# A change to a kernel

A Trainium2 kernel in Tile. Each change is traced through the code before it is run; then its result is given, and at the end why.

## The inputs

From the reference program:

~~~python
D_MODEL = 1024
BATCH = 1
SEQ = 512
DEPTH = 1
DEC_BATCH = 1
DEC_SEQ = 64
PAST_LEN = 128
CHUNK = 64
Q_BLOCK = 128
ROPE_THETA = 10000.0
NORM_EPS = 1e-6
NEG_INF = -1e30
MIX_WIDTH = D_MODEL
DIFF_HEADS = 4
DIFF_HEAD_DIM = 64
DIFF_WIDTH = DIFF_HEADS * 2 * DIFF_HEAD_DIM
MLA_HEADS = 4
MLA_Q_LORA = 256
MLA_KV_LORA = 128
MLA_NOPE = 128
MLA_ROPE = 64
MLA_V = 128
MLA_WIDTH = MLA_HEADS * MLA_V
MLA_SCALE = (MLA_NOPE + MLA_ROPE) ** -0.5
OFF_DQ = 0
OFF_DK = OFF_DQ + DIFF_WIDTH
OFF_DV = OFF_DK + DIFF_WIDTH
OFF_CQ = OFF_DV + DIFF_WIDTH
OFF_CKV = OFF_CQ + MLA_Q_LORA
OFF_KR = OFF_CKV + MLA_KV_LORA
IN_COLS = OFF_KR + MLA_ROPE
D_FF = 2816
CONV_W = 3
kernel_name = "hymba_diff_mla_convffn_stream_step"
_drawn_inputs = setup_inputs
def setup_inputs(seed: int = 0) -> dict:
    key = jax.random.key(seed)
    ks = jax.random.split(key, 32)
    f32 = jnp.float32
    def nrm(k, shape, scale=1.0):
        return jax.random.normal(k, shape, f32) * scale
    def gain(k, shape):
        return 1.0 + 0.05 * jax.random.normal(k, shape, f32)
    return {
        "x_prompt": nrm(ks[0], (BATCH, SEQ, D_MODEL)),
        "x_sample": nrm(ks[1], (DEC_BATCH, DEC_SEQ, D_MODEL)),
        "cache_diff_k": nrm(ks[2], (DEPTH, DEC_BATCH, PAST_LEN, DIFF_HEADS, 2, DIFF_HEAD_DIM)),
        "cache_diff_v": nrm(ks[3], (DEPTH, DEC_BATCH, PAST_LEN, DIFF_HEADS, 2 * DIFF_HEAD_DIM)),
        "cache_mla_ckv": nrm(ks[4], (DEPTH, DEC_BATCH, PAST_LEN, MLA_KV_LORA)),
        "cache_mla_krope": nrm(ks[5], (DEPTH, DEC_BATCH, PAST_LEN, MLA_ROPE)),
        "state_conv": nrm(ks[6], (DEPTH, DEC_BATCH, CONV_W - 1, D_FF)),
        "g_attn": gain(ks[7], (DEPTH, D_MODEL)),
        "w_in": nrm(ks[8], (DEPTH, D_MODEL, IN_COLS), D_MODEL ** -0.5),
        "lambda_q1": nrm(ks[9], (DEPTH, DIFF_HEAD_DIM), 0.1),
        "lambda_k1": nrm(ks[10], (DEPTH, DIFF_HEAD_DIM), 0.1),
        "lambda_q2": nrm(ks[11], (DEPTH, DIFF_HEAD_DIM), 0.1),
        "lambda_k2": nrm(ks[12], (DEPTH, DIFF_HEAD_DIM), 0.1),
        "g_diff_sub": gain(ks[13], (DEPTH, 2 * DIFF_HEAD_DIM)),
        "g_q_lora": gain(ks[14], (DEPTH, MLA_Q_LORA)),
        "w_q_b": nrm(ks[15], (DEPTH, MLA_Q_LORA, MLA_HEADS * (MLA_NOPE + MLA_ROPE)), MLA_Q_LORA ** -0.5),
        "g_kv_lora": gain(ks[16], (DEPTH, MLA_KV_LORA)),
        "w_kv_b": nrm(ks[17], (DEPTH, MLA_KV_LORA, MLA_HEADS * (MLA_NOPE + MLA_V)), MLA_KV_LORA ** -0.5),
        "w_out": nrm(ks[18], (DEPTH, MIX_WIDTH, D_MODEL), MIX_WIDTH ** -0.5),
        "g_ffn": gain(ks[19], (DEPTH, D_MODEL)),
        "w_up": nrm(ks[20], (DEPTH, D_MODEL, 2 * D_FF), D_MODEL ** -0.5),
        "w_conv": nrm(ks[21], (DEPTH, CONV_W, D_FF), CONV_W ** -0.5),
        "b_conv": nrm(ks[22], (DEPTH, D_FF), 0.01),
        "w_down": nrm(ks[23], (DEPTH, D_FF, D_MODEL), D_FF ** -0.5),
        "g_final": gain(ks[24], (D_MODEL,)),
    }
def setup_inputs(seed=0):
    import zlib
    import numpy as np
    out = dict(_drawn_inputs(seed))
    spreads = {}
    factors = {'lambda_q1': 18.539,
     'lambda_k1': 36.357,
     'g_q_lora': 8.0,
     'b_conv': 8.0,
     'lambda_q2': 8.0,
     'lambda_k2': 8.0}
    for name, (base, spread) in spreads.items():
        noise = np.random.default_rng([zlib.crc32(name.encode()), seed]).standard_normal(out[name].shape)
        drawn = base * np.exp(spread * noise) if base else spread * noise
        out[name] = __import__('jax').numpy.asarray(drawn.astype(out[name].dtype))
    for name, factor in factors.items():
        out[name] = (out[name] * factor).astype(out[name].dtype)
    return out
~~~

## The kernel

This version passes the check below.

~~~python
import math
from contextlib import ExitStack
import numpy as np
import concourse.bacc as bacc
import concourse.bass as bass
import concourse.tile as tile
from concourse import mybir
from concourse._compat import with_exitstack
from concourse.bass_utils import run_bass_kernel_spmd
F32 = mybir.dt.float32
F32R = mybir.dt.float32r
AF = mybir.ActivationFunctionType
ALU = mybir.AluOpType
AX = mybir.AxisListType
P = 128
D = 1024
KD = D // P
SEQ = 512
DEC = 64
PAST = 128
T = SEQ + DEC
TK = SEQ + PAST + DEC
HEADS = 4
DFF = 2816
NJ = DFF // P
CHUNK = 64
EPS = 1e-6
NEG = -1e30
LAM0 = 0.8 - 0.6 * math.exp(0.0)
MSCALE = 192.0 ** -0.5
DSCALE = 64.0 ** -0.5
GRP = ((0, 256), (256, 320))
SEGS = (4, 4, 4, 3, 3, 4)
V_GA, V_GF, V_GO = 0, 8, 16
V_GQ, V_GKV, V_GS = 24, 26, 27
V_CW, V_CB, V_ST = 28, 94, 116
V_LAM = 160
V_N = 160 + 256
@with_exitstack
def stream_step(ctx: ExitStack, tc: tile.TileContext, i, o):
    nc = tc.nc
    sb = ctx.enter_context(tc.tile_pool(name="sb", bufs=1))
    ps = ctx.enter_context(tc.tile_pool(name="ps", bufs=1, space=bass.MemoryType.PSUM))
    PS_BUFS = {"acc": 2, "S": 4, "T": 1, "O": 1}
    def psum(tag, name):
        return ps.tile([P, 512], F32, tag=tag, bufs=PS_BUFS[tag], name=name)
    def tmp(name, shape=(P, 580), tag="t", bufs=4, dt=F32):
        return sb.tile(list(shape), dt, tag=tag, bufs=bufs, name=name)
    def small(name, n, tag="sm"):
        return sb.tile([P, n], F32, tag=tag, bufs=16 if tag == "sm" else 8, name=name)
    def tt(out, a, b, op, eng=None):
        (eng or nc.vector).tensor_tensor(out=out, in0=a, in1=b, op=op)
    def stt(out, a, s, b, op0, op1):
        nc.vector.scalar_tensor_tensor(out=out, in0=a, scalar=s, in1=b, op0=op0, op1=op1)
    def split(hi, lo, src, eng=None):
        nc.scalar.copy(out=hi, in_=src)
        tt(lo, src, hi.bitcast(F32), ALU.subtract, eng)
    class Weights:
        def __init__(self, src, n, name):
            self.raw = sb.tile([P, 1024], F32, tag="wraw", bufs=3, name=name + "r")
            nc.sync.dma_start(out=self.raw[:, :n], in_=src)
            self.n = n
            self.name = name
            self.hi = self.lo = None
        def split(self, eng=None):
            n = self.n
            self.hi = sb.tile([P, 1024], F32R, tag="whi", bufs=4, name=self.name + "h")
            self.lo = sb.tile([P, 1024], F32R, tag="wlo", bufs=4, name=self.name + "l")
            split(self.hi[:, :n], self.lo[:, :n], self.raw[:, :n], eng)
            return self
    def mm3(out, w, wcols, x, xcols, k, first, last):
        wh, wl = w.hi[:, wcols], w.lo[:, wcols]
        xh, xl = x[0][k][:, xcols], x[1][k][:, xcols]
        nc.tensor.matmul(out, lhsT=wh, rhs=xh, start=first, stop=False)
        nc.tensor.matmul(out, lhsT=wh, rhs=xl, start=False, stop=False)
        nc.tensor.matmul(out, lhsT=wl, rhs=xh, start=False, stop=last)
    def gemm(out, w, woff, x, ks, xcols, m=P):
        for n, k in enumerate(ks):
            mm3(out, w, slice(woff + n * m, woff + (n + 1) * m), x, xcols, k,
                n == 0, n == len(ks) - 1)
    def quarters(name, dt=F32R):
        tiles = [sb.tile([P, 4, T], dt, tag="X", bufs=4, name=f"{name}{n}") for n in range(2)]
        return [tiles[k // 4][:, k % 4] for k in range(KD)], tiles
    vec = sb.tile([P, V_N], F32, tag="vec", name="vec")
    nc.sync.dma_start(out=vec, in_=i["vec"])
    ident = sb.tile([P, P], F32, tag="ident", name="ident")
    ones = sb.tile([P, P], F32, tag="ones", name="ones")
    mhalf = sb.tile([P, 1], F32, tag="mhalf", name="mhalf")
    nc.vector.memset(ones, 1.0)
    nc.vector.memset(mhalf, -0.5)
    def rsqrt_small(out, ms):
        tt(out, ms, mhalf[:ms.shape[0]].broadcast_to(list(ms.shape)), ALU.pow, nc.gpsimd)
    def norm_cols(sqs, cn, n, tag="acc", out=None):
        nt = (cn + P - 1) // P
        pc = psum(tag, "ncol")
        for t in range(nt):
            w = min(P, cn - t * P)
            for m, sq in enumerate(sqs):
                nc.tensor.matmul(pc[:w, t:t + 1], lhsT=sq[:, t * P:t * P + w], rhs=ones[:, 0:1],
                                 start=(m == 0), stop=(m == len(sqs) - 1))
        return norm_tail(pc, cn, n, out)
    def norm_tail(pc, cn, n, out=None):
        nt = (cn + P - 1) // P
        full = cn // P
        ms = small("ms", nt, "sn")
        if full < nt:
            nc.gpsimd.memset(ms[:, full:nt], 1.0)
            nc.vector.tensor_scalar(out=ms[:cn - full * P, full:nt], in0=pc[:cn - full * P, full:nt],
                                    scalar1=1.0 / n, scalar2=EPS, op0=ALU.mult, op1=ALU.add)
        nc.vector.tensor_scalar(out=ms[:, :full], in0=pc[:, :full], scalar1=1.0 / n, scalar2=EPS,
                                op0=ALU.mult, op1=ALU.add)
        rc = out if out is not None else small("rc", nt, "sn")
        rsqrt_small(rc[:, :nt], ms)
        return rc
    def spread(rc, c0, cn, tag="acc"):
        nt = (cn + P - 1) // P
        diag = tmp("diag", (P, 3, P), tag="ob", bufs=3)
        tt(diag[:, :nt, :], ident.unsqueeze(1).broadcast_to([P, nt, P]),
           rc[:, c0 // P:c0 // P + nt].unsqueeze(2).broadcast_to([P, nt, P]), ALU.mult)
        pb = psum(tag, "rbc")
        nc.tensor.matmul(pb[:, :cn], lhsT=ones, rhs=diag.rearrange("p a b -> p (a b)")[:, :cn],
                         start=True, stop=True)
        return pb
    warm = small("warm", 1)
    nc.scalar.activation(out=warm, in_=ones[:, 0:1], func=AF.Exp)
    (xh, xht), (xl, xlt) = quarters("xh"), quarters("xl")
    X = (xh, xl)
    xraw = sb.tile([P, KD, T], F32, tag="X3", name="xraw")
    w_k = []
    for k in range(KD):
        nc.sync.dma_start(out=xraw[:, k, :], in_=i["xT"][:, k, :])
        if k in (0, 3):
            w_k.append(Weights(i["w_in"][len(w_k)], 1024, f"wk{k}"))
    w_q = [Weights(i["w_in"][2], 1024, "wq0")]
    nc.sync.dma_start(out=ident, in_=i["ident"])
    sqt = sb.tile([P, KD, T], F32, tag="M", bufs=2, name="sqt")
    for k in range(KD):
        g = vec[:, V_GA + k:V_GA + k + 1]
        nc.scalar.activation(out=xh[k], in_=xraw[:, k, :], func=AF.Copy, scale=g)
        stt(xl[k], xraw[:, k, :], g, xh[k].bitcast(F32), ALU.mult, ALU.subtract)
        if k in (0, 3):
            w_k[k // 3].split()
        if k % 2 == 0:
            nc.scalar.activation(out=sqt[:, k, :], in_=xraw[:, k, :], func=AF.Square)
        else:
            tt(sqt[:, k, :], xraw[:, k, :], xraw[:, k, :], ALU.mult, nc.gpsimd)
            tt(sqt[:, k - 1, :], sqt[:, k - 1, :], sqt[:, k, :], ALU.add)
    cs = []
    for name in ("cos", "sin"):
        raw = tmp(name)
        nc.sync.dma_start(out=raw[:, :T], in_=i[name])
        cs.append(raw)
    w_q[0].split()
    w_q.append(Weights(i["w_in"][3], 1024, "wq1").split(nc.gpsimd))
    r_col = sb.tile([P, 5], F32, tag="rcol", name="r_col")
    norm_cols([sqt[:, k, :] for k in range(0, KD, 2)], T, D, "O", r_col)
    r_bc = sb.tile([P, T], F32, tag="r", name="r_bc")
    tabs = [tmp(name + "r", tag="rtab", bufs=2) for name in ("cos", "sin")]
    for c0, cn in GRP:
        pb = spread(r_col, c0, cn, "S")
        for n in range(2):
            tt(tabs[n][:, c0:c0 + cn], cs[n][:, c0:c0 + cn], pb[:, :cn], ALU.mult)
        nc.scalar.copy(out=r_bc[:, c0:c0 + cn], in_=pb[:, :cn])
    lv = vec[:, V_LAM:V_LAM + 256].rearrange("p (a b d) -> p a b d", a=2, b=2)
    lprod = tmp("lprod", (P, 2, 64), tag="rd", bufs=2)
    tt(lprod, lv[:, :, 0, :], lv[:, :, 1, :], ALU.mult)
    lsum = small("lsum", 2)
    nc.vector.tensor_reduce(out=lsum, in_=lprod, axis=AX.X, op=ALU.add)
    lexp = small("lexp", 2)
    nc.scalar.activation(out=lexp, in_=lsum, func=AF.Exp)
    nlam = sb.tile([P, 1], F32, tag="nlam", name="nlam")
    tt(nlam, lexp[:, 1:2], lexp[:, 0:1], ALU.subtract)
    nc.vector.tensor_scalar(out=nlam, in0=nlam, scalar1=-LAM0, scalar2=None, op0=ALU.add)
    gsub = sb.tile([P, 1], F32, tag="gsub", name="gsub")
    nc.vector.tensor_scalar(out=gsub, in0=vec[:, V_GS:V_GS + 1], scalar1=1.0 - LAM0, scalar2=None,
                            op0=ALU.mult)
    qkT = sb.tile([P, HEADS, T + TK], F32, tag="X3", name="qkT")
    qT = qkT[:, :, :T]
    kT = qkT[:, :, T:]
    vd = sb.tile([P, 6, 512], F32, tag="vd", name="vd")
    nc.sync.dma_start(out=kT[:, :, SEQ:SEQ + PAST], in_=i["c_dk"])
    nc.sync.dma_start(out=vd[:, 4, :], in_=i["c_dv"])
    def rope_evac(pa, c0, cn, ctab, stab, scale):
        out = []
        for tab in (ctab, stab):
            pr = tmp("pr", (P, 320), tag="rp", bufs=4)
            if scale is None:
                tt(pr[:, :cn], pa[:, :cn], tab[:, c0:c0 + cn], ALU.mult)
            else:
                stt(pr[:, :cn], pa[:, :cn], scale, tab[:, c0:c0 + cn], ALU.mult, ALU.mult)
            out.append(pr)
        return out
    def rope_pair(ws, x, ks, ctab, stab, stA, stB, scale, tags=("acc", "acc")):
        for g, (c0, cn) in enumerate(GRP):
            prods = []
            for n in range(2):
                acc = psum(tags[g], f"rp{n}")
                gemm(acc[:, :cn], ws[n], 0 if ws[0] is not ws[1] else n * len(ks) * P, x, ks,
                     slice(c0, c0 + cn))
                prods.append(rope_evac(acc, c0, cn, ctab, stab, scale))
            (ac, as_), (bc, bs) = prods
            tt(stA[:, c0:c0 + cn], ac[:, :cn], bs[:, :cn], ALU.subtract)
            tt(stB[:, c0:c0 + cn], bc[:, :cn], as_[:, :cn], ALU.add)
    def qk_pair(ws, pair, is_k, tags=("acc", "acc")):
        st = [tmp(f"st{n}") for n in range(2)]
        rope_pair(ws, X, range(KD), tabs[0], tabs[1], st[0], st[1], None if is_k else DSCALE, tags)
        for n in range(2):
            for hm in range(4):
                h, m = 2 * pair + hm // 2, hm % 2
                rows = slice(64 * m + 32 * n, 64 * m + 32 * n + 32)
                src = st[n][32 * hm:32 * hm + 32, :]
                if is_k:
                    nc.sync.dma_start(out=kT[rows, h, 0:SEQ], in_=src[:, 0:SEQ])
                    nc.sync.dma_start(out=kT[rows, h, SEQ + PAST:TK], in_=src[:, SEQ:T])
                else:
                    nc.sync.dma_start(out=qT[rows, h, :], in_=src[:, :T])
            if is_k:
                nc.sync.dma_start(out=o["kd"][2 * pair + n], in_=st[n][:, :T])
    def load_pair(idx):
        return [Weights(i["w_in"][idx + n], 1024, f"wi{idx + n}").split() for n in range(2)]
    qk_pair(w_k, 0, True, ("acc", "S"))
    qk_pair(w_q, 0, False, ("T", "acc"))
    lat = sb.tile([P, 2 * (2 * T + TK)], F32R, tag="M", bufs=2, name="lat")
    cq = lat[:, :4 * T].rearrange("p (s k t) -> p s k t", s=2, k=2)
    ckv = lat[:, 4 * T:].rearrange("p (s t) -> p s t", s=2)
    CQ = tuple([cq[:, n, k] for k in range(2)] for n in range(2))
    def latent(ws, n, gcol, outs, store):
        raws = []
        for w in ws:
            c = tmp("lc")
            for c0, cn in GRP:
                acc = psum("acc", "lacc")
                gemm(acc[:, :cn], w, 0, X, range(KD), slice(c0, c0 + cn))
                tt(c[:, c0:c0 + cn], acc[:, :cn], r_bc[:, c0:c0 + cn], ALU.mult)
            raws.append(c)
        for c0, cn in GRP:
            sqs = []
            for m, c in enumerate(raws):
                sq = tmp("lsq", (P, 320), tag="rp", bufs=4)
                nc.scalar.activation(out=sq[:, :cn], in_=c[:, c0:c0 + cn], func=AF.Square)
                sqs.append(sq)
            pb = spread(norm_cols(sqs, cn, n, "O"), 0, cn, "O")
            for m, c in enumerate(raws):
                stt(c[:, c0:c0 + cn], c[:, c0:c0 + cn], vec[:, gcol + m:gcol + m + 1], pb[:, :cn],
                    ALU.mult, ALU.mult)
        for m, c in enumerate(raws):
            for hi, lo, src in outs(m, c):
                split(hi, lo, src)
            if store is not None:
                nc.sync.dma_start(out=store, in_=c[:, :T])
    latent([Weights(i["w_in"][8 + n], 1024, f"wcq{n}").split() for n in range(2)], 256, V_GQ,
           lambda m, c: [(cq[:, 0, m, :], cq[:, 1, m, :], c[:, :T])], None)
    latent([Weights(i["w_in"][10], 1024, "wckv").split()], 128, V_GKV,
           lambda m, c: [(ckv[:, 0, 0:SEQ], ckv[:, 1, 0:SEQ], c[:, 0:SEQ]),
                         (ckv[:, 0, SEQ + PAST:TK], ckv[:, 1, SEQ + PAST:TK], c[:, SEQ:T])], o["ckv"])
    cc = tmp("cc", (P, P), tag="rd", bufs=2)
    nc.sync.dma_start(out=cc, in_=i["c_ckv"])
    split(ckv[:, 0, SEQ:SEQ + PAST], ckv[:, 1, SEQ:SEQ + PAST], cc)
    wv = [Weights(i["w_v"][n], 1024, f"wv{n}").split() for n in range(4)]
    xs = sb.tile([P, KD, P], F32R, tag="xs", name="xs")
    for n in range(2):
        nc.vector.tensor_copy(out=xs[:, 4 * n:4 * n + 4, 0:DEC], in_=xht[n][:, :, SEQ:T])
        nc.vector.tensor_copy(out=xs[:, 4 * n:4 * n + 4, DEC:P], in_=xlt[n][:, :, SEQ:T])
    for t in range(5):
        acc = psum("acc", "pv")
        for k in range(KD):
            wh = wv[k // 2].hi[:, (k % 2) * 512:(k % 2) * 512 + 512]
            wl = wv[k // 2].lo[:, (k % 2) * 512:(k % 2) * 512 + 512]
            a = xs[:, k, :] if t == 4 else xh[k][:, t * P:(t + 1) * P]
            nc.tensor.matmul(acc, lhsT=a, rhs=wh, start=(k == 0), stop=False)
            nc.tensor.matmul(acc, lhsT=a, rhs=wl, start=False, stop=(t == 4 and k == KD - 1))
            if t < 4:
                nc.tensor.matmul(acc, lhsT=xl[k][:, t * P:(t + 1) * P], rhs=wh, start=False,
                                 stop=(k == KD - 1))
        if t < 4:
            nc.scalar.activation(out=vd[:, t, :], in_=acc, func=AF.Copy, scale=r_col[:, t:t + 1])
        else:
            dst = vd[:DEC, 5, :]
            nc.scalar.copy(out=dst, in_=acc[DEC:P])
            tt(dst, dst, acc[:DEC], ALU.add)
            nc.scalar.activation(out=dst, in_=dst, func=AF.Copy, scale=r_col[:DEC, 4:5])
    nc.sync.dma_start(out=o["vp"], in_=vd[:, 0:4, :])
    nc.sync.dma_start(out=o["vs"], in_=vd[:DEC, 5, :])
    mixd = sb.tile([P, 2, HEADS, T], F32R, tag="M", bufs=2, name="mixd")
    def softmax(S, nk, masked, sums, name):
        m = sums.shape[1]
        Sv = S[:, :m * nk].rearrange("p (m k) -> p m k", m=m)
        if masked:
            nc.vector.memset(Sv[0:64, :, nk - 64:nk], NEG)
        nmax = small("nmax", 2)
        nc.vector.tensor_reduce(out=nmax[:, :m], in_=Sv, axis=AX.X, op=ALU.max, negate=True)
        ps_ = []
        for n in range(m):
            p = sb.tile([P, 512], F32, tag="P", bufs=4, name=name)
            nc.scalar.activation(out=p[:, :nk], in_=Sv[:, n], func=AF.Exp, bias=nmax[:, n:n + 1],
                                 accum_out=sums[:, n:n + 1])
            ps_.append(p)
        return ps_
    def transposed(a, nk, name):
        pt_ps = psum("T", "tp")
        pt = sb.tile([P, 512], F32, tag="PT", bufs=3, name=name)
        nb = (nk + P - 1) // P
        for n in range(nb):
            w = min(P, nk - n * P)
            nc.tensor.transpose(out=pt_ps[:w, n * P:n * P + P], in_=a[:, n * P:n * P + w],
                                identity=ident)
        full = nk // P * P
        nc.scalar.copy(out=pt[:, :full], in_=pt_ps[:, :full])
        if full < nk:
            nc.scalar.copy(out=pt[:nk - full, full:full + P], in_=pt_ps[:nk - full, full:full + P])
        return pt
    def diff_probs(score, nk, masked, sums):
        pr = []
        for m in range(2):
            S = psum("S", "S")
            score(S[:, :nk], m)
            pr += softmax(S, nk, masked, sums[:, m:m + 1], "p")
        p0, p1 = pr
        c1 = small("c1", 2)
        nc.vector.reciprocal(out=c1[:, 0:1], in_=sums[:, 1:2])
        stt(c1[:, 1:2], sums[:, 0:1], nlam, c1[:, 0:1], ALU.mult, ALU.mult)
        stt(p0[:, :nk], p1[:, :nk], c1[:, 1:2], p0[:, :nk], ALU.mult, ALU.add)
        return transposed(p0, nk, "aT")
    def diff_block(h, b, sums):
        nk = P * (b + 1)
        def score(S, m):
            nc.tensor.matmul(S, lhsT=qT[64 * m:64 * m + 64, h, b * P:(b + 1) * P],
                             rhs=kT[64 * m:64 * m + 64, h, 0:nk], start=True, stop=True)
        return diff_probs(score, nk, True, sums)
    def diff_sample(pair, sums):
        nk = PAST + DEC
        def score(S, m):
            for e in range(2):
                h = 2 * pair + e
                nc.tensor.matmul(S[64 * e:64 * e + 64], lhsT=qT[64 * m:64 * m + 64, h, SEQ:T],
                                 rhs=kT[64 * m:64 * m + 64, h, SEQ:TK], start=True, stop=True)
        return diff_probs(score, nk, False, sums)
    def av_block(O, ocols, v, h, b, pt):
        for n in range(b + 1):
            nc.tensor.matmul(O[:, ocols], lhsT=v[:, n, h * P:(h + 1) * P], rhs=pt[:, n * P:(n + 1) * P],
                             start=(n == 0), stop=(n == b))
    def av_sample(O, ocols, v, h, pt):
        e = h % 2
        nc.tensor.matmul(O[:, ocols], lhsT=v[:, 4, h * P:(h + 1) * P], rhs=pt[:, 64 * e:64 * e + 64],
                         start=True, stop=False)
        nc.tensor.matmul(O[:, ocols], lhsT=v[:DEC, 5, h * P:(h + 1) * P],
                         rhs=pt[:DEC, P + 64 * e:P + 64 * e + 64], start=False, stop=True)
    def diff_norm(O, n, sums, store):
        width = n * P
        ss = small("oss", n)
        for c in range(n):
            sq = tmp("osq", (P, P), tag="rd", bufs=2)
            nc.scalar.activation(out=sq, in_=O[:, c * P:(c + 1) * P], func=AF.Square,
                                 accum_out=ss[:, c:c + 1])
        ms = small("oms", n)
        s0 = sums[:, :, 0]
        stt(ms, s0, EPS, s0, ALU.mult, ALU.mult)
        stt(ms, ss, 1.0 / P, ms, ALU.mult, ALU.add)
        rn = small("orn", n)
        rsqrt_small(rn, ms)
        ob = sb.tile([P, 512], F32, tag="PT", bufs=3, name="ob")
        tt(ob[:, :width].rearrange("p (a b) -> p a b", b=P), O[:, :width].rearrange("p (a b) -> p a b", b=P),
           rn.unsqueeze(2).broadcast_to([P, n, P]), ALU.mult)
        ot = psum("T", "ot")
        for c in range(n):
            nc.tensor.transpose(out=ot[:, c * P:(c + 1) * P], in_=ob[:, c * P:(c + 1) * P], identity=ident)
        for hi, lo, cols in store:
            nc.scalar.activation(out=hi, in_=ot[:, cols], func=AF.Copy, scale=gsub)
            stt(lo, ot[:, cols], gsub, hi.bitcast(F32), ALU.mult, ALU.subtract)
    def av_tokens(O, orow, ocols, pts, n):
        for m, (lhsT, rhs) in enumerate(pts):
            nc.tensor.matmul(O[orow, ocols], lhsT=lhsT, rhs=rhs, start=(m == 0), stop=(m == n - 1))
    def diff_head(h):
        O = psum("O", "O")
        hc = slice(h * P, (h + 1) * P)
        sums = sb.tile([P, 4, 2], F32, tag="sums", bufs=3, name="sums")
        for b in range(4):
            pt = diff_block(h, b, sums[:, b])
            av_tokens(O, slice(0, P), slice(b * P, b * P + P),
                      [(pt[:, n * P:(n + 1) * P], vd[:, n, hc]) for n in range(b + 1)], b + 1)
        diff_norm(O, 4, sums, [(mixd[:, 0, h, 0:SEQ], mixd[:, 1, h, 0:SEQ], slice(0, SEQ))])
    def diff_pair(pair):
        diff_head(2 * pair)
        diff_head(2 * pair + 1)
        sums = sb.tile([P, 1, 2], F32, tag="sums", bufs=3, name="ssums")
        pt = diff_sample(pair, sums[:, 0])
        O = psum("O", "Os")
        for e in range(2):
            h = 2 * pair + e
            hc = slice(h * P, (h + 1) * P)
            av_tokens(O, slice(64 * e, 64 * e + 64), slice(0, P),
                      [(pt[:, 64 * e:64 * e + 64], vd[:, 4, hc]),
                       (pt[:DEC, P + 64 * e:P + 64 * e + 64], vd[:DEC, 5, hc])], 2)
        diff_norm(O, 1, sums, [(mixd[:, 0, 2 * pair + e, SEQ:T], mixd[:, 1, 2 * pair + e, SEQ:T],
                          slice(64 * e, 64 * e + 64)) for e in range(2)])
    diff_pair(0)
    qk_pair(load_pair(4), 1, True)
    qk_pair(load_pair(6), 1, False)
    wkr = Weights(i["w_kr"], 512, "wkr").split()
    krr = tmp("krr")
    for c0, cn in GRP:
        acc = psum("acc", "kracc")
        gemm(acc[:DEC, :cn], wkr, 0, X, range(KD), slice(c0, c0 + cn), m=DEC)
        nc.scalar.copy(out=krr[:DEC, c0:c0 + cn], in_=acc[:DEC, :cn])
    qn = sb.tile([P, HEADS, T], F32, tag="X", bufs=4, name="qn")
    qr = sb.tile([P, HEADS * T], F32R, tag="X", bufs=4, name="qr")
    qrp = qr[:, :HEADS * SEQ].rearrange("p (h t) -> p h t", h=HEADS)
    qrs = qr[:, HEADS * SEQ:]
    kr = sb.tile([P, 2, TK], F32R, tag="X", bufs=4, name="kr")
    knp = sb.tile([P, HEADS, SEQ], F32, tag="X", bufs=4, name="knp")
    kns = sb.tile([P, HEADS, PAST + DEC], F32, tag="kns", name="kns")
    krs = tmp("krs")
    nc.sync.dma_start(out=krs[0:32, :T], in_=krr[32:64, :T])
    nc.sync.dma_start(out=krs[32:64, :T], in_=krr[0:32, :T])
    ck, sk = tabs[0], tabs[1]
    kro = tmp("kro")
    tt(kro[:DEC, :T], krr[:DEC, :T], ck[:DEC, :T], ALU.mult)
    tt(krs[:DEC, :T], krs[:DEC, :T], sk[:DEC, :T], ALU.mult)
    tt(kro[0:32, :T], kro[0:32, :T], krs[0:32, :T], ALU.subtract)
    tt(kro[32:64, :T], kro[32:64, :T], krs[32:64, :T], ALU.add)
    nc.sync.dma_start(out=o["kr"], in_=kro[:DEC, :T])
    krd = tmp("krd", (P, TK), tag="krd", bufs=1)
    for e in range(2):
        rows = slice(64 * e, 64 * e + 64)
        nc.sync.dma_start(out=krd[rows, 0:SEQ], in_=kro[:DEC, 0:SEQ])
        nc.sync.dma_start(out=krd[rows, SEQ + PAST:TK], in_=kro[:DEC, SEQ:T])
        nc.sync.dma_start(out=krd[rows, SEQ:SEQ + PAST], in_=i["c_kr"])
    nc.scalar.copy(out=kr[:, 0, :], in_=krd)
    tt(kr[:DEC, 1, :], krd[:DEC], kr.bitcast(F32)[:DEC, 0, :], ALU.subtract)
    diff_pair(1)
    mtab = []
    for name in ("cos", "sin"):
        raw = tmp(name)
        nc.sync.dma_start(out=raw[:, :T], in_=i[name])
        mtab.append(raw)
    wr = Weights(i["w_qb"][:, 1024:], 512, "wqr").split()
    st = [tmp(f"qst{n}") for n in range(2)]
    rope_pair([wr, wr], CQ, range(2), mtab[0], mtab[1], st[0], st[1], MSCALE)
    for h in range(HEADS):
        qd = tmp("qd")
        for e in range(4):
            nc.sync.dma_start(out=qd[32 * e:32 * e + 32, :T], in_=st[e % 2][32 * h:32 * h + 32, :T])
        for dst, src in ((qrp[:, h, :], qd[:, :SEQ]), (qrs[:, h * DEC:(h + 1) * DEC], qd[:, SEQ:T])):
            nc.scalar.copy(out=dst, in_=src)
            tt(dst[DEC:P], src[DEC:P], dst.bitcast(F32)[DEC:P], ALU.subtract)
    wn = Weights(i["w_qb"][:, 0:1024], 1024, "wqn").split()
    for h in range(HEADS):
        for c0, cn in GRP:
            acc = psum("acc", "qnacc")
            gemm(acc[:, :cn], wn, h * 256, CQ, range(2), slice(c0, c0 + cn))
            nc.scalar.activation(out=qn[:, h, c0:c0 + cn], in_=acc[:, :cn], func=AF.Copy, scale=MSCALE)
    wkv = Weights(i["w_kvb"], 1024, "wkv").split()
    CK = ([ckv[:, 0]], [ckv[:, 1]])
    for h in range(HEADS):
        for c0, cn, dst in ((0, 256, knp), (256, 256, knp), (SEQ, PAST + DEC, kns)):
            acc = psum("acc", "knacc")
            gemm(acc[:, :cn], wkv, h * P, CK, range(1), slice(c0, c0 + cn))
            nc.scalar.copy(out=dst[:, h, c0 % SEQ:c0 % SEQ + cn], in_=acc[:, :cn])
    vm = sb.tile([P, 6, 512], F32, tag="vd", name="vm")
    for t in range(6):
        m = P if t < 5 else DEC
        a, b = ckv[:, 0, t * P:t * P + m], ckv[:, 1, t * P:t * P + m]
        acc = psum("acc", "vmacc")
        nc.tensor.matmul(acc[:m], lhsT=a, rhs=wkv.hi[:, 512:], start=True, stop=False)
        nc.tensor.matmul(acc[:m], lhsT=a, rhs=wkv.lo[:, 512:], start=False, stop=False)
        nc.tensor.matmul(acc[:m], lhsT=b, rhs=wkv.hi[:, 512:], start=False, stop=True)
        nc.scalar.copy(out=vm[:m, t, :], in_=acc[:m])
    SCALE_ENG = nc.vector
    mixm = sb.tile([P, 2, HEADS, T], F32R, tag="M", bufs=2, name="mixm")
    def mla_scores(S, h, b):
        nk = P * (b + 1)
        q = slice(b * P, b * P + P)
        nc.tensor.matmul(S[:, :nk], lhsT=qn[:, h, q], rhs=knp[:, h, :nk], start=True, stop=False)
        nc.tensor.matmul(S[:, :nk], lhsT=qrp[:, h, q], rhs=kr[:, 0, :nk], start=False, stop=False)
        nc.tensor.matmul(S[:, :nk], lhsT=qrp[:DEC, h, q], rhs=kr[:DEC, 1, :nk], start=False, stop=True)
    def mla_sample_scores(S, h):
        nk = PAST + DEC
        nc.tensor.matmul(S[:, :nk], lhsT=qrs[:, h * DEC:h * DEC + P], rhs=kr[:, 0, SEQ:TK], start=True, stop=False)
        nc.tensor.matmul(S[:, :nk], lhsT=qrs[:DEC, h * DEC:h * DEC + P], rhs=kr[:DEC, 1, SEQ:TK],
                         start=False, stop=False)
        for e in range(2):
            nc.tensor.matmul(S[64 * e:64 * e + 64, :nk], lhsT=qn[:, h + e, SEQ:T], rhs=kns[:, h + e, :],
                             start=False, stop=True)
    def mla_probs(S, nk, b):
        sums = small("msum", 1)
        p, = softmax(S, nk, b is not None, sums, "p")
        rs = small("mrs", 1)
        nc.vector.reciprocal(out=rs, in_=sums)
        SCALE_ENG.tensor_scalar(out=p[:, :nk], in0=p[:, :nk], scalar1=rs, scalar2=1.0, op0=ALU.mult,
                                op1=ALU.mult)
        return transposed(p, nk, "pT")
    def mla_group(grp):
        c0, cn = GRP[grp]
        sampleT = None
        for h in range(HEADS):
            O = psum("O", "Om")
            for n, b in enumerate((2 * grp, 2 * grp + 1)):
                nk = P * (b + 1)
                S = psum("S", "Sm")
                mla_scores(S, h, b)
                av_block(O, slice(n * P, n * P + P), vm, h, b, mla_probs(S, nk, b))
            if grp == 1:
                if h % 2 == 0:
                    S = psum("S", "Sms")
                    mla_sample_scores(S, h)
                    sampleT = mla_probs(S, PAST + DEC, None)
                av_sample(O, slice(256, 320), vm, h, sampleT)
            ob = tmp("omb", (P, 320), tag="ob", bufs=3)
            nc.scalar.copy(out=ob[:, :cn], in_=O[:, :cn])
            split(mixm[:, 0, h, c0:c0 + cn], mixm[:, 1, h, c0:c0 + cn], ob[:, :cn])
    mla_group(0)
    mla_group(1)
    x1 = sb.tile([P, KD, T], F32, tag="X3", name="x1")
    nc.sync.dma_start(out=x1, in_=i["xT"])
    H2 = (quarters("h2h")[0], quarters("h2l")[0])
    def out_gemm(w, half, seg, x, ks, grp, f, tag="acc"):
        c0, cn = GRP[grp]
        acc = psum(tag, "yacc")
        gemm(acc[:, :cn], w, half, x, ks, slice(c0, c0 + cn))
        dst = x1[:, f, c0:c0 + cn]
        tt(dst, dst, acc[:, :cn], ALU.add)
    class Norm:
        def __init__(self, grp, name):
            self.c0, self.cn = GRP[grp]
            self.acc = tmp(name, (P, 320), tag="rtab", bufs=2)
            self.n = 0
        def add(self, f):
            src = x1[:, f, self.c0:self.c0 + self.cn]
            acc = self.acc[:, :self.cn]
            if self.n == 0:
                nc.scalar.activation(out=acc, in_=src, func=AF.Square)
            else:
                sq = tmp("nsq", (P, 320), tag="rd", bufs=2)
                nc.scalar.activation(out=sq[:, :self.cn], in_=src, func=AF.Square)
                tt(acc, acc, sq[:, :self.cn], ALU.add, nc.vector if f == 7 else nc.gpsimd)
            self.n += 1
        def finish(self):
            return spread(norm_cols([self.acc], self.cn, D, "O"), 0, self.cn, "O")
    MD = tuple([mixd[:, n, k] for k in range(HEADS)] for n in range(2))
    MM = tuple([mixm[:, n, k] for k in range(HEADS)] for n in range(2))
    for fp in range(4):
        w = Weights(i["w_out"][0, fp], 1024, f"wo{fp}").split()
        for e in range(2):
            for grp in range(2):
                out_gemm(w, e * 512, 0, MD, range(4), grp, 2 * fp + e)
    wo = [Weights(i["w_out"][1, fp], 1024, f"wp{fp}").split() for fp in range(4)]
    for grp in range(2):
        c0, cn = GRP[grp]
        nrm = Norm(grp, f"n2{grp}")
        for f in range(8):
            out_gemm(wo[f // 2], (f % 2) * 512, 1, MM, range(4), grp, f, ("acc", "S")[grp])
            nrm.add(f)
        rn = nrm.finish()
        for k in range(KD):
            t = tmp("h2t", (P, 320), tag="rp", bufs=4)
            stt(t[:, :cn], x1[:, k, c0:c0 + cn], vec[:, V_GF + k:V_GF + k + 1], rn[:, :cn],
                ALU.mult, ALU.mult)
            split(H2[0][k][:, c0:c0 + cn], H2[1][k][:, c0:c0 + cn], t[:, :cn])
    cst = sb.tile([P, NJ, 4], F32, tag="cst", name="cst")
    zero = sb.tile([P, 2], F32, tag="zero", name="zero")
    nc.vector.memset(zero, 0.0)
    UP_TAGS = ("acc", "S")
    def up(j, act, slot):
        wg = Weights(i["w_up"][NJ + j], 1024, f"wg{j}").split()
        wu = Weights(i["w_up"][j], 1024, f"wu{j}").split()
        G = tmp("G", tag="rtab", bufs=2)
        nc.gpsimd.tensor_copy(out=G[:, 0:2], in_=zero)
        nc.gpsimd.tensor_copy(out=G[:, 514:516], in_=vec[:, V_ST + 2 * j:V_ST + 2 * j + 2])
        us = []
        for n, (c0, cn) in enumerate(GRP):
            acc = psum(("acc", "S")[n], "gacc")
            gemm(acc[:, :cn], wg, 0, H2, range(KD), slice(c0, c0 + cn))
            if n == 0:
                nc.scalar.copy(out=G[:, 2:258], in_=acc[:, :256])
            else:
                nc.scalar.copy(out=G[:, 258:514], in_=acc[:, :256])
                nc.scalar.copy(out=G[:, 516:580], in_=acc[:, 256:320])
        for n, (c0, cn) in enumerate(GRP):
            acc = psum(("acc", "S")[n], "uacc")
            gemm(acc[:, :cn], wu, 0, H2, range(KD), slice(c0, c0 + cn))
            us.append(acc)
        nc.gpsimd.tensor_copy(out=cst[:, j, 0:2], in_=G[:, 512:514])
        nc.gpsimd.tensor_copy(out=cst[:, j, 2:4], in_=G[:, 578:580])
        cw = [vec[:, V_CW + 3 * j + n:V_CW + 3 * j + n + 1] for n in range(3)]
        cb = vec[:, V_CB + j:V_CB + j + 1]
        c = tmp("conv", tag="t", bufs=4)
        nc.vector.tensor_scalar(out=c[:, :578], in0=G[:, 0:578], scalar1=cw[0], scalar2=cb,
                                op0=ALU.mult, op1=ALU.add)
        stt(c[:, :578], G[:, 1:579], cw[1], c[:, :578], ALU.mult, ALU.add)
        stt(c[:, :578], G[:, 2:580], cw[2], c[:, :578], ALU.mult, ALU.add)
        a = tmp("silu", tag="t", bufs=4)
        nc.scalar.activation(out=a[:, :578], in_=c[:, :578], func=AF.Silu)
        tt(c[:, 0:256], a[:, 0:256], us[0][:, :256], ALU.mult)
        tt(c[:, 256:512], a[:, 256:512], us[1][:, :256], ALU.mult)
        tt(c[:, 512:576], a[:, 514:578], us[1][:, 256:320], ALU.mult)
        split(act[:, 0, slot, :], act[:, 1, slot, :], c[:, :T])
    def down_w(s, base, fp):
        n = SEGS[s]
        return Weights(i[f"w_dn{s}"][fp], 2 * n * P, f"wd{s}{fp}").split()
    def down(s, act, last):
        n = SEGS[s]
        A = tuple([act[:, m, k] for k in range(n)] for m in range(2))
        if not last:
            for fp in range(4):
                w = down_w(s, 0, fp)
                for e in range(2):
                    for grp in range(2):
                        out_gemm(w, e * n * P, 2, A, range(n), grp, 2 * fp + e, tag=("T", "O")[grp])
            return
        ws = [down_w(s, 0, fp) for fp in range(4)]
        for grp in range(2):
            c0, cn = GRP[grp]
            nrm = Norm(grp, f"nf{grp}")
            for f in range(8):
                out_gemm(ws[f // 2], (f % 2) * n * P, 2, A, range(n), grp, f, tag=("acc", "S")[grp])
                nrm.add(f)
            rn = nrm.finish()
            for f in range(8):
                y = x1[:, f, c0:c0 + cn]
                stt(y, y, vec[:, V_GO + f:V_GO + f + 1], rn[:, :cn], ALU.mult, ALU.mult)
                nc.sync.dma_start(out=o["y"][f, :, c0:c0 + cn], in_=y)
    acts = []
    j = 0
    for s, n in enumerate(SEGS):
        act = sb.tile([P, 2, n, T], F32R, tag="M", bufs=2, name=f"act{s}")
        acts.append(act)
        for slot in range(n):
            up(j, act, slot)
            j += 1
        if s > 0:
            down(s - 1, acts[s - 1], False)
    nc.sync.dma_start(out=o["conv"], in_=cst)
    down(len(SEGS) - 1, acts[-1], True)
def _tables():
    inv = (np.float32(10000.0) ** (-np.arange(32, dtype=np.float32) * np.float32(2.0 / 64))).astype(np.float32)
    pos = np.concatenate([np.arange(SEQ), PAST + np.arange(DEC)]).astype(np.float32)
    ang = (pos[:, None] * inv[None, :]).astype(np.float32).astype(np.float64)
    cos = np.tile(np.cos(ang).T, (4, 1))
    sin = np.tile(np.sin(ang).T, (4, 1))
    f = lambda a: np.ascontiguousarray(a.astype(np.float32))
    return f(cos), f(sin)
def _ktiles(w):
    k, n = w.shape
    return np.ascontiguousarray(w.reshape(k // P, P, n).transpose(1, 0, 2)).reshape(P, -1)
def _layout(a):
    a = {k: np.asarray(v) for k, v in a.items()}
    d = {}
    x = np.concatenate([a["x_prompt"][0], a["x_sample"][0]], 0)
    d["xT"] = np.ascontiguousarray(x.T.reshape(KD, P, T).transpose(1, 0, 2))
    w_in = a["w_in"][0]
    tiles = []
    for pair in range(2):
        for off in (512, 0):
            for half in range(2):
                cols = np.concatenate([off + (4 * pair + hm) * 64 + 32 * half + np.arange(32)
                                       for hm in range(4)])
                tiles.append(w_in[:, cols])
    tiles += [w_in[:, 1536:1664], w_in[:, 1664:1792], w_in[:, 1792:1920]]
    d["w_in"] = np.stack([_ktiles(t) for t in tiles])
    d["w_kr"] = _ktiles(w_in[:, 1920:1984])
    wv = _ktiles(w_in[:, 1024:1536]).reshape(P, 4, 1024)
    d["w_v"] = np.ascontiguousarray(wv.transpose(1, 0, 2))
    wq = a["w_q_b"][0].reshape(256, 4, 192)
    nope = [_ktiles(wq[:, h, :128]) for h in range(4)]
    rope = [_ktiles(wq[:, :, 128 + 32 * n:160 + 32 * n].reshape(256, 128)) for n in range(2)]
    d["w_qb"] = np.ascontiguousarray(np.concatenate(nope + rope, 1))
    wk = a["w_kv_b"][0].reshape(128, 4, 256)
    d["w_kvb"] = np.ascontiguousarray(np.concatenate([wk[:, :, :128].reshape(128, 512),
                                                      wk[:, :, 128:].reshape(128, 512)], 1))
    wo = a["w_out"][0].reshape(2, 4, P, 4, 2, P)
    d["w_out"] = np.ascontiguousarray(wo.transpose(0, 3, 2, 4, 1, 5)).reshape(2, 4, P, 1024)
    wu = a["w_up"][0].reshape(KD, P, 2 * NJ, P)
    d["w_up"] = np.ascontiguousarray(wu.transpose(2, 1, 0, 3)).reshape(2 * NJ, P, 1024)
    wd = a["w_down"][0].reshape(NJ, P, 4, 2, P)
    j = 0
    for s, n in enumerate(SEGS):
        d[f"w_dn{s}"] = np.ascontiguousarray(wd[j:j + n].transpose(2, 1, 3, 0, 4)).reshape(4, P, 2 * n * P)
        j += n
    d["c_dk"] = np.ascontiguousarray(a["cache_diff_k"][0, 0].transpose(2, 3, 1, 0)).reshape(P, 4, PAST)
    d["c_dv"] = np.ascontiguousarray(a["cache_diff_v"][0, 0]).reshape(PAST, 512)
    d["c_ckv"] = np.ascontiguousarray(a["cache_mla_ckv"][0, 0].T)
    d["c_kr"] = np.ascontiguousarray(a["cache_mla_krope"][0, 0].T)
    fm = lambda v: v.reshape(-1, P).T
    lam = np.concatenate([a["lambda_q1"][0], a["lambda_k1"][0], a["lambda_q2"][0], a["lambda_k2"][0]])
    d["vec"] = np.ascontiguousarray(np.concatenate([
        fm(a["g_attn"][0]), fm(a["g_ffn"][0]), fm(a["g_final"]), fm(a["g_q_lora"][0]),
        fm(a["g_kv_lora"][0]), fm(a["g_diff_sub"][0]),
        a["w_conv"][0].reshape(3, NJ, P).transpose(2, 1, 0).reshape(P, -1),
        fm(a["b_conv"][0]),
        a["state_conv"][0, 0].reshape(2, NJ, P).transpose(2, 1, 0).reshape(P, -1),
        np.tile(lam[None], (P, 1))], 1))
    d["cos"], d["sin"] = _tables()
    d["ident"] = np.eye(P, dtype=np.float32)
    return d
_OUTS = {"kd": (4, P, T), "vp": (P, 4, 512), "vs": (DEC, 512), "ckv": (P, T), "kr": (DEC, T),
         "conv": (P, NJ, 4), "y": (KD, P, T)}
def kernel(**inputs):
    arrays = {"in_" + k: v for k, v in _layout(inputs).items()}
    nc = bacc.Bacc("TRN2", target_bir_lowering=False, num_devices=1)
    ins = {k[3:]: nc.dram_tensor(k, v.shape, mybir.dt.from_np(v.dtype), kind="ExternalInput").ap()
           for k, v in arrays.items()}
    outs = {k: nc.dram_tensor("out_" + k, s, F32, kind="ExternalOutput").ap() for k, s in _OUTS.items()}
    with tile.TileContext(nc) as tc:
        stream_step(tc, ins, outs)
    r = run_bass_kernel_spmd(nc, [arrays], core_ids=[0])
    g = {k: np.asarray(r.results[0]["out_" + k]) for k in _OUTS}
    y = g["y"].reshape(D, T).T
    kd = g["kd"].reshape(2, 2, 4, 32, T).transpose(4, 0, 2, 1, 3).reshape(T, 4, 2, 64)
    vp = g["vp"].transpose(1, 0, 2).reshape(SEQ, 4, 128)
    vs = g["vs"].reshape(DEC, 4, 128)
    ckv = g["ckv"].T
    kr = g["kr"].T
    conv = g["conv"].transpose(2, 1, 0).reshape(4, DFF)
    c = np.ascontiguousarray
    return (c(y[None, :SEQ]), c(y[None, SEQ:]),
            c(kd[None, None, :SEQ]), c(vp[None, None]), c(ckv[None, None, :SEQ]), c(kr[None, None, :SEQ]),
            c(conv[None, None, :2]),
            c(kd[None, None, SEQ:]), c(vs[None, None]), c(ckv[None, None, SEQ:]), c(kr[None, None, SEQ:]),
            c(conv[None, None, 2:]))
~~~

## The check

Each version is built for the chip and then run in the instruction-level simulator with its race detector on. The run must end, and the outputs must be finite and agree with the reference within bounds. A version can fail by a data race, a semaphore race, a deadlock, NaN or inf, wrong values, a read of memory that it has not written, or a refusal by the build. The simulator fills memory that was never written with NaN and refuses most reads of bytes that still belong to an earlier tile. Tile gives a tile its slot at its first write; tiles of one tag take their slots in the order in which the code first writes them, while other ready work may be reordered; a deadlock over slots is found when the kernel is built.

## Change 1, to the kernel above

~~~diff
--- before.py
+++ after.py
@@ -21,6 +21,9 @@
 T = SEQ + DEC
 TK = SEQ + PAST + DEC
 HEADS = 4
+RATIO0 = 1.4
+RATIO1 = 1.1
+RATIO2 = 1.0
 DFF = 2816
 NJ = DFF // P
 CHUNK = 64
@@ -201,9 +204,31 @@
             (ac, as_), (bc, bs) = prods
             tt(stA[:, c0:c0 + cn], ac[:, :cn], bs[:, :cn], ALU.subtract)
             tt(stB[:, c0:c0 + cn], bc[:, :cn], as_[:, :cn], ALU.add)
+            yield 6 * len(ks) * cn
+    def run(g):
+        for _ in g:
+            pass
+    def merge(a, b, ratio):
+        ca = cb = 0.0
+        live = [True, True]
+        while any(live):
+            pick = 0 if live[0] and (not live[1] or ca * ratio <= cb) else 1
+            try:
+                c = next((a, b)[pick])
+                if pick == 0:
+                    ca += c
+                else:
+                    cb += c
+            except StopIteration:
+                live[pick] = False
+    def chain(*gs):
+        for g in gs:
+            yield from g
     def qk_pair(ws, pair, is_k, tags=("acc", "acc")):
         st = [tmp(f"st{n}") for n in range(2)]
-        rope_pair(ws, X, range(KD), tabs[0], tabs[1], st[0], st[1], None if is_k else DSCALE, tags)
+        if callable(ws):
+            ws = ws()
+        yield from rope_pair(ws, X, range(KD), tabs[0], tabs[1], st[0], st[1], None if is_k else DSCALE, tags)
         for n in range(2):
             for hm in range(4):
                 h, m = 2 * pair + hm // 2, hm % 2
@@ -218,8 +243,8 @@
                 nc.sync.dma_start(out=o["kd"][2 * pair + n], in_=st[n][:, :T])
     def load_pair(idx):
         return [Weights(i["w_in"][idx + n], 1024, f"wi{idx + n}").split() for n in range(2)]
-    qk_pair(w_k, 0, True, ("acc", "S"))
-    qk_pair(w_q, 0, False, ("T", "acc"))
+    run(qk_pair(w_k, 0, True, ("acc", "S")))
+    run(qk_pair(w_q, 0, False, ("T", "acc")))
     lat = sb.tile([P, 2 * (2 * T + TK)], F32R, tag="M", bufs=2, name="lat")
     cq = lat[:, :4 * T].rearrange("p (s k t) -> p s k t", s=2, k=2)
     ckv = lat[:, 4 * T:].rearrange("p (s t) -> p s t", s=2)
@@ -378,10 +403,11 @@
             pt = diff_block(h, b, sums[:, b])
             av_tokens(O, slice(0, P), slice(b * P, b * P + P),
                       [(pt[:, n * P:(n + 1) * P], vd[:, n, hc]) for n in range(b + 1)], b + 1)
+            yield (b + 1) * P * 14
         diff_norm(O, 4, sums, [(mixd[:, 0, h, 0:SEQ], mixd[:, 1, h, 0:SEQ], slice(0, SEQ))])
     def diff_pair(pair):
-        diff_head(2 * pair)
-        diff_head(2 * pair + 1)
+        yield from diff_head(2 * pair)
+        yield from diff_head(2 * pair + 1)
         sums = sb.tile([P, 1, 2], F32, tag="sums", bufs=3, name="ssums")
         pt = diff_sample(pair, sums[:, 0])
         O = psum("O", "Os")
@@ -393,15 +419,7 @@
                        (pt[:DEC, P + 64 * e:P + 64 * e + 64], vd[:DEC, 5, hc])], 2)
         diff_norm(O, 1, sums, [(mixd[:, 0, 2 * pair + e, SEQ:T], mixd[:, 1, 2 * pair + e, SEQ:T],
                           slice(64 * e, 64 * e + 64)) for e in range(2)])
-    diff_pair(0)
-    qk_pair(load_pair(4), 1, True)
-    qk_pair(load_pair(6), 1, False)
-    wkr = Weights(i["w_kr"], 512, "wkr").split()
-    krr = tmp("krr")
-    for c0, cn in GRP:
-        acc = psum("acc", "kracc")
-        gemm(acc[:DEC, :cn], wkr, 0, X, range(KD), slice(c0, c0 + cn), m=DEC)
-        nc.scalar.copy(out=krr[:DEC, c0:c0 + cn], in_=acc[:DEC, :cn])
+        yield 2 * P * 14
     qn = sb.tile([P, HEADS, T], F32, tag="X", bufs=4, name="qn")
     qr = sb.tile([P, HEADS * T], F32R, tag="X", bufs=4, name="qr")
     qrp = qr[:, :HEADS * SEQ].rearrange("p (h t) -> p h t", h=HEADS)
@@ -409,53 +427,68 @@
     kr = sb.tile([P, 2, TK], F32R, tag="X", bufs=4, name="kr")
     knp = sb.tile([P, HEADS, SEQ], F32, tag="X", bufs=4, name="knp")
     kns = sb.tile([P, HEADS, PAST + DEC], F32, tag="kns", name="kns")
-    krs = tmp("krs")
-    nc.sync.dma_start(out=krs[0:32, :T], in_=krr[32:64, :T])
-    nc.sync.dma_start(out=krs[32:64, :T], in_=krr[0:32, :T])
-    ck, sk = tabs[0], tabs[1]
-    kro = tmp("kro")
-    tt(kro[:DEC, :T], krr[:DEC, :T], ck[:DEC, :T], ALU.mult)
-    tt(krs[:DEC, :T], krs[:DEC, :T], sk[:DEC, :T], ALU.mult)
-    tt(kro[0:32, :T], kro[0:32, :T], krs[0:32, :T], ALU.subtract)
-    tt(kro[32:64, :T], kro[32:64, :T], krs[32:64, :T], ALU.add)
-    nc.sync.dma_start(out=o["kr"], in_=kro[:DEC, :T])
-    krd = tmp("krd", (P, TK), tag="krd", bufs=1)
-    for e in range(2):
-        rows = slice(64 * e, 64 * e + 64)
-        nc.sync.dma_start(out=krd[rows, 0:SEQ], in_=kro[:DEC, 0:SEQ])
-        nc.sync.dma_start(out=krd[rows, SEQ + PAST:TK], in_=kro[:DEC, SEQ:T])
-        nc.sync.dma_start(out=krd[rows, SEQ:SEQ + PAST], in_=i["c_kr"])
-    nc.scalar.copy(out=kr[:, 0, :], in_=krd)
-    tt(kr[:DEC, 1, :], krd[:DEC], kr.bitcast(F32)[:DEC, 0, :], ALU.subtract)
-    diff_pair(1)
-    mtab = []
-    for name in ("cos", "sin"):
-        raw = tmp(name)
-        nc.sync.dma_start(out=raw[:, :T], in_=i[name])
-        mtab.append(raw)
-    wr = Weights(i["w_qb"][:, 1024:], 512, "wqr").split()
-    st = [tmp(f"qst{n}") for n in range(2)]
-    rope_pair([wr, wr], CQ, range(2), mtab[0], mtab[1], st[0], st[1], MSCALE)
-    for h in range(HEADS):
-        qd = tmp("qd")
-        for e in range(4):
-            nc.sync.dma_start(out=qd[32 * e:32 * e + 32, :T], in_=st[e % 2][32 * h:32 * h + 32, :T])
-        for dst, src in ((qrp[:, h, :], qd[:, :SEQ]), (qrs[:, h * DEC:(h + 1) * DEC], qd[:, SEQ:T])):
-            nc.scalar.copy(out=dst, in_=src)
-            tt(dst[DEC:P], src[DEC:P], dst.bitcast(F32)[DEC:P], ALU.subtract)
-    wn = Weights(i["w_qb"][:, 0:1024], 1024, "wqn").split()
-    for h in range(HEADS):
+    lw = {}
+    def shared_key():
+        wkr = Weights(i["w_kr"], 512, "wkr").split()
+        krr = tmp("krr")
         for c0, cn in GRP:
-            acc = psum("acc", "qnacc")
-            gemm(acc[:, :cn], wn, h * 256, CQ, range(2), slice(c0, c0 + cn))
-            nc.scalar.activation(out=qn[:, h, c0:c0 + cn], in_=acc[:, :cn], func=AF.Copy, scale=MSCALE)
-    wkv = Weights(i["w_kvb"], 1024, "wkv").split()
-    CK = ([ckv[:, 0]], [ckv[:, 1]])
-    for h in range(HEADS):
-        for c0, cn, dst in ((0, 256, knp), (256, 256, knp), (SEQ, PAST + DEC, kns)):
-            acc = psum("acc", "knacc")
-            gemm(acc[:, :cn], wkv, h * P, CK, range(1), slice(c0, c0 + cn))
-            nc.scalar.copy(out=dst[:, h, c0 % SEQ:c0 % SEQ + cn], in_=acc[:, :cn])
+            acc = psum("acc", "kracc")
+            gemm(acc[:DEC, :cn], wkr, 0, X, range(KD), slice(c0, c0 + cn), m=DEC)
+            nc.scalar.copy(out=krr[:DEC, c0:c0 + cn], in_=acc[:DEC, :cn])
+            yield 24 * cn
+        krs = tmp("krs")
+        nc.sync.dma_start(out=krs[0:32, :T], in_=krr[32:64, :T])
+        nc.sync.dma_start(out=krs[32:64, :T], in_=krr[0:32, :T])
+        ck, sk = tabs[0], tabs[1]
+        kro = tmp("kro")
+        tt(kro[:DEC, :T], krr[:DEC, :T], ck[:DEC, :T], ALU.mult)
+        tt(krs[:DEC, :T], krs[:DEC, :T], sk[:DEC, :T], ALU.mult)
+        tt(kro[0:32, :T], kro[0:32, :T], krs[0:32, :T], ALU.subtract)
+        tt(kro[32:64, :T], kro[32:64, :T], krs[32:64, :T], ALU.add)
+        nc.sync.dma_start(out=o["kr"], in_=kro[:DEC, :T])
+        krd = tmp("krd", (P, TK), tag="krd", bufs=1)
+        for e in range(2):
+            rows = slice(64 * e, 64 * e + 64)
+            nc.sync.dma_start(out=krd[rows, 0:SEQ], in_=kro[:DEC, 0:SEQ])
+            nc.sync.dma_start(out=krd[rows, SEQ + PAST:TK], in_=kro[:DEC, SEQ:T])
+            nc.sync.dma_start(out=krd[rows, SEQ:SEQ + PAST], in_=i["c_kr"])
+        nc.scalar.copy(out=kr[:, 0, :], in_=krd)
+        tt(kr[:DEC, 1, :], krd[:DEC], kr.bitcast(F32)[:DEC, 0, :], ALU.subtract)
+    def latent_up():
+        mtab = []
+        for name in ("cos", "sin"):
+            raw = tmp(name)
+            nc.sync.dma_start(out=raw[:, :T], in_=i[name])
+            mtab.append(raw)
+        wr = Weights(i["w_qb"][:, 1024:], 512, "wqr").split()
+        st = [tmp(f"qst{n}") for n in range(2)]
+        yield from rope_pair([wr, wr], CQ, range(2), mtab[0], mtab[1], st[0], st[1], MSCALE)
+        for h in range(HEADS):
+            qd = tmp("qd")
+            for e in range(4):
+                nc.sync.dma_start(out=qd[32 * e:32 * e + 32, :T], in_=st[e % 2][32 * h:32 * h + 32, :T])
+            for dst, src in ((qrp[:, h, :], qd[:, :SEQ]), (qrs[:, h * DEC:(h + 1) * DEC], qd[:, SEQ:T])):
+                nc.scalar.copy(out=dst, in_=src)
+                tt(dst[DEC:P], src[DEC:P], dst.bitcast(F32)[DEC:P], ALU.subtract)
+        wn = Weights(i["w_qb"][:, 0:1024], 1024, "wqn").split()
+        for h in range(HEADS):
+            for c0, cn in GRP:
+                acc = psum("acc", "qnacc")
+                gemm(acc[:, :cn], wn, h * 256, CQ, range(2), slice(c0, c0 + cn))
+                nc.scalar.activation(out=qn[:, h, c0:c0 + cn], in_=acc[:, :cn], func=AF.Copy, scale=MSCALE)
+                yield 6 * cn
+        lw["wkv"] = wkv = Weights(i["w_kvb"], 1024, "wkv").split()
+        CK = ([ckv[:, 0]], [ckv[:, 1]])
+        for h in range(HEADS):
+            for c0, cn, dst in ((0, 256, knp), (256, 256, knp), (SEQ, PAST + DEC, kns)):
+                acc = psum("acc", "knacc")
+                gemm(acc[:, :cn], wkv, h * P, CK, range(1), slice(c0, c0 + cn))
+                nc.scalar.copy(out=dst[:, h, c0 % SEQ:c0 % SEQ + cn], in_=acc[:, :cn])
+                yield 3 * cn
+    merge(diff_pair(0), chain(qk_pair(lambda: load_pair(4), 1, True),
+                              qk_pair(lambda: load_pair(6), 1, False)), RATIO0)
+    merge(diff_pair(1), chain(shared_key(), latent_up()), RATIO1)
+    wkv = lw["wkv"]
     vm = sb.tile([P, 6, 512], F32, tag="vd", name="vm")
     for t in range(6):
         m = P if t < 5 else DEC
@@ -499,6 +532,7 @@
                 S = psum("S", "Sm")
                 mla_scores(S, h, b)
                 av_block(O, slice(n * P, n * P + P), vm, h, b, mla_probs(S, nk, b))
+                yield nk * 12
             if grp == 1:
                 if h % 2 == 0:
                     S = psum("S", "Sms")
@@ -508,8 +542,6 @@
             ob = tmp("omb", (P, 320), tag="ob", bufs=3)
             nc.scalar.copy(out=ob[:, :cn], in_=O[:, :cn])
             split(mixm[:, 0, h, c0:c0 + cn], mixm[:, 1, h, c0:c0 + cn], ob[:, :cn])
-    mla_group(0)
-    mla_group(1)
     x1 = sb.tile([P, KD, T], F32, tag="X3", name="x1")
     nc.sync.dma_start(out=x1, in_=i["xT"])
     H2 = (quarters("h2h")[0], quarters("h2l")[0])
@@ -538,11 +570,14 @@
             return spread(norm_cols([self.acc], self.cn, D, "O"), 0, self.cn, "O")
     MD = tuple([mixd[:, n, k] for k in range(HEADS)] for n in range(2))
     MM = tuple([mixm[:, n, k] for k in range(HEADS)] for n in range(2))
-    for fp in range(4):
-        w = Weights(i["w_out"][0, fp], 1024, f"wo{fp}").split()
-        for e in range(2):
-            for grp in range(2):
-                out_gemm(w, e * 512, 0, MD, range(4), grp, 2 * fp + e)
+    def out_diff():
+        for fp in range(4):
+            w = Weights(i["w_out"][0, fp], 1024, f"wo{fp}").split()
+            for e in range(2):
+                for grp in range(2):
+                    out_gemm(w, e * 512, 0, MD, range(4), grp, 2 * fp + e)
+                    yield 12 * GRP[grp][1]
+    merge(chain(mla_group(0), mla_group(1)), out_diff(), RATIO2)
     wo = [Weights(i["w_out"][1, fp], 1024, f"wp{fp}").split() for fp in range(4)]
     for grp in range(2):
         c0, cn = GRP[grp]
~~~

### Trace

1. Hunks in order.
- `RATIO0..2`: Python floats, no memory.
- `rope_pair` gains a `yield` after each group. `run`, `merge` and `chain` are new. `qk_pair` becomes a generator that may call `ws()`.
- The first two `qk_pair` calls go through `run`.
- `diff_head` and `diff_pair` become generators (PSUM tags S, T, O; SBUF tags P, PT, rd, sums, sm; `mixd`).
- The inline MLA preparation becomes `shared_key` and `latent_up` (PSUM acc; tags t, rp, krd, X, kns, wraw/whi/wlo). `wkv` passes through `lw`.
- Two merges replace the sequential calls.
- `mla_group` yields per block. `x1` and its load now stand before the MLA groups, and `out_diff` is merged with them.

2. Does any generator go unconsumed, leaving its work unissued? `rope_pair` is called in `qk_pair` and `latent_up`, both with `yield from`. `diff_head` is called twice with `yield from`. The early `qk_pair` calls sit in `run`, and the later ones in `chain`. `mla_group` is called twice, in `chain`. `latent` is still a plain function. No call is lost.

3. Does `merge` drain both sides? First trip: ca = cb = 0, so 0 <= 0 picks a. In merge 0 the first `next` emits block b=0 and returns 1*128*14 = 1792. Then 1792*1.4 = 2508.8 > 0 picks b, which returns 6*8*256 = 12288. Then a returns 3584 (ca = 5376, times 1.4 is 7526 <= 12288) and a again returns 5376 (ca = 10752, times 1.4 is 15053 > 12288), so b is next. At the end: if a is dead, the test `live[0]` fails and pick is 1, which must be live because `any(live)` held. If b is dead, `not live[1]` gives 0. Code after a last yield (the DMAs of `qk_pair`, `diff_norm` of a head, the tail of `mla_group`) runs on the following `next`, before StopIteration. Both sides finish before `merge` returns.

4. Names. In `qk_pair`, `callable(ws)` is false for the lists `w_k` and `w_q`. For the lambdas, `ws` becomes the loaded pair when that generator starts, so `load_pair(6)` is issued after pair 4 is used. `wkv` inside `latent_up` is local and is stored by `lw["wkv"] = wkv = ...`; `wkv = lw["wkv"]` follows the merge that drains it. `qn`, `qr`, `kr`, `knp`, `kns`, `CQ`, `ckv` and `krd` are bound before or inside use. `MD`, `MM`, `out_gemm` and `x1` are bound before merge 2 runs. `SCALE_ENG` and `mixm` are bound after merge 1 and before `mla_group` first runs.

5. Data order in merge 0. `diff_pair(0)` reads `qT` and `kT` at heads 0 and 1, whose DMAs were emitted by the two `run` calls. The other stream writes heads 2*1 and 2*1+1, that is 2 and 3. `vd` is complete. `diff_pair(1)` reads heads 2 and 3 only in merge 1, after merge 0 drained the `qk_pair` DMAs. Every read still follows its writer in trace order, so Tile sees a read-after-write dependency.

6. Data order in merge 1. `shared_key` writes `kr` and `latent_up` writes `qn`, `qr`, `knp`, `kns`; apart from the subtracts that read `kr` and `qr` back in the generator that writes them, all are read only in `mla_scores` and `mla_sample_scores`, after the merge. `tabs` is still the rope table in `shared_key`, since `latent_up` loads its own tables into `mtab`. `latent_up` reads `lat` (tag M), while `diff_norm` writes `mixd` (tag M): two slots, with sqt then mixd in one and lat in the other. Both stay live, as the two buffers permit.

7. Tag X, 4 slots held by xh (two tiles) and xl (two). Can a new X tile be first written before some read of the old ones is emitted? First writes are `kr` in `shared_key`, then `qr`, `qn`, `knp`. The last readers are the `kracc` gemms, emitted before `kr` in the same generator; all pair-1 gemms were drained in merge 0. Four new tiles replace four released ones. h2h and h2l are only named before merge 2; their first writes come after it, when `qn`, `qr`, `kr`, `knp` have had their last readers.

8. Could slots lock between streams? A stalled pair would need each stream to hold something the other wants. `diff_head` and `mla_group` hold the single "O" bank across yields. The partner streams call `psum("acc", ...)` only: `rope_pair` with its default tags, `kracc`, `qnacc`, `knacc`, and `out_gemm` with its default "acc". The "T" bank (1) and S (4) belong only to the attention side. SBUF: attention first writes P, PT, sums, sm, rd, ob and M; the partners first write t, rp, krd, X, kns, whi/wlo/wraw. The sets are disjoint, so each tag's first-write sequence is its stream's own.

9. The t tag within stream b: krr, krs, kro (3), then cos, sin, st0, st1 (4 live together), then four qd. `krr` and `kro` have finished readers (`krs`, `kro`, `krd` copies) before st0 needs a slot; qd0 follows the last reads of cos and sin in `rope_evac`. With bufs=4 this closes without needing anything from the other stream.

10. Weights. In merge 1: wkr, wqr, wqn, wkv, against whi/wlo of 4. wkv survives to the vm loop while no other weight is loaded until `out_diff`, after vm. In `out_diff`, one pair is live per fp, then `wo` takes 4 slots for wp0..3, each freed by earlier gemms.

11. Accumulation groups. The Trainium skill's PSUM page says a first matmul clears the written bits over the whole 2 KiB bank in the quadrants it writes. Could a yield leave a group open while another starts in its bank? In `diff_head` the yield follows `av_tokens`, whose last matmul has stop at m == n-1. In `mla_group` it follows the full `av_block`. In `out_diff` it follows a full gemm. Different tags lie in different banks. Starting column b+1 clears only bits; columns already finished keep their data and are not accumulated again.

12. `x1` on tag X3 (one slot). Its DMA is emitted after merge 1, so every `qT`/`kT` read of `diff_pair(1)` precedes it; `mla_scores` uses qn/qr/kr, never `qkT`. `out_diff` adds into `x1` after this load. The second `w_out` half comes after merge 2, so the sum order per f is kept.

13. Tag M in merge 2: `mixm` takes lat's slot, whose last readers are the vm matmuls, emitted earlier. `out_diff` reads `mixd`, completed by `diff_pair(1)`. act0 comes only after `MD` and `MM` are fully read. Tag vd: `vm` follows all `vd` reads, drained in merge 1.

14. sampleT in PT (3 slots): set at h=0, then two pT tiles at h=1 before its last read. That is three live at most, and no partner allocates PT.

15. Weighing. Arithmetic, operands and tile sizes are unchanged; only the emission order moves. The riskiest new overlap is the single "O" bank held across yields beside the partner's PSUM use. It is closed by `acc = psum(tag, "yacc")` with default `tag="acc"` and by the acc-only calls of `latent_up`. No fault was found; the forecast is a pass, with a small residual for scheduler behaviour under the new priorities.

Verdict before the run: it passes the check (chance of passing: 94 in 100).

### Result

The version passed the check.

## Why change 1 passed

A near version read memory that it had not written, or went out of bounds:

~~~text
RuntimeError: Attempt to read data for sbuf tensor qkT_196 (id: 43) accessed memory that's potentially conflicting with
  - xraw_74 (line 130, id: 15)
~~~

From that version to this one:

~~~diff
--- before.py
+++ after.py
@@ -22,5 +22,6 @@
 TK = SEQ + PAST + DEC
 HEADS = 4
-RATIO1 = 1.3
+RATIO0 = 1.4
+RATIO1 = 1.1
 RATIO2 = 1.0
 DFF = 2816
@@ -485,7 +486,7 @@
                 nc.scalar.copy(out=dst[:, h, c0 % SEQ:c0 % SEQ + cn], in_=acc[:, :cn])
                 yield 3 * cn
-    merge(chain(diff_pair(0), diff_pair(1)),
-          chain(qk_pair(lambda: load_pair(4), 1, True), qk_pair(lambda: load_pair(6), 1, False),
-                shared_key(), latent_up()), RATIO1)
+    merge(diff_pair(0), chain(qk_pair(lambda: load_pair(4), 1, True),
+                              qk_pair(lambda: load_pair(6), 1, False)), RATIO0)
+    merge(diff_pair(1), chain(shared_key(), latent_up()), RATIO1)
     wkv = lw["wkv"]
     vm = sb.tile([P, 6, 512], F32, tag="vd", name="vm")
~~~

The place most likely to break is the read of heads 2 and 3 of `qkT` by `diff_pair(1)`. The rows `qT[rows, h, :]` of those heads are written by the DMAs that `qk_pair` emits after its last `yield`. Here `merge(diff_pair(0), chain(qk_pair(...), qk_pair(...)), RATIO0)` runs both streams to StopIteration, so those DMAs are emitted before the second `merge` starts `diff_pair(1)`.

The near version chained both `diff_pair` calls against the projections at ratio 1.3. Hand count, not run: `diff_pair(0)` yields 2 × 17920 + 3584 = 39424. The two `qk_pair` calls yield 12288 + 15360 each, 55296 in all. When `cb` reaches 55296, the q pair's last group is computed but its DMAs still wait for the next `next`. Since 39424 × 1.3 = 51251 <= 55296, `merge` picks `diff_head(2)`, which reads `qT` of head 2.

`qkT` shares tag X3, one slot, with `xraw`, so the unwritten rows still hold `xraw` bytes. The message names exactly that pair of tiles. It does not name the head, so head 2 of `qT` is likely.

The deciding rule is from the code and the check: Tile orders a read after writes already emitted, and cannot order it after one that comes later.

The trace in hindsight. Step 5 decided it: `diff_pair(1)` reads heads 2 and 3 only after merge 0 has drained the `qk_pair` DMAs. Step 3 supplied the needed fact that code after a last yield still runs within `merge`. 

Step 15 ranked the "O" bank held across yields as the riskiest overlap. The near version's failure was instead at the read that step 5 covers. The pass settles, for the simulator, the slot questions of steps 7 to 10 and 14 and the residual doubt about the scheduler. It settles nothing about the chip.

To carry over. When straight-line kernel code becomes generators interleaved by cost, check each part of a tile that one stream writes and another reads: the writes, including those emitted after the producer's last yield, must be emitted before the first read of that part whatever the ratio, as a drained `merge` guarantees here.
